# Hybrid pooling and state-space block with convolutional feed-forward layer and final norm

A Trainium2 kernel in Tile, and a series of changes to it. Each change is traced through the code, then its result is given.

The kernel normalises the tokens in six pieces, transposes them through PSUM, and runs pooling, state-space, gate and output projections, followed by a feed-forward layer and a last norm. Operands are split into `hi` and `lo` parts in F32R, and three matmuls per tile accumulate in PSUM; both feed-forward products use a seven-product scheme listed in `ORDER` and `DORDER`. In the last phase each key runs twice, for `h` 0 and 1, stepping `k0` by two over eleven pairs: `s_tile` loads stored activations, `t_make` builds `w_down` pairs in thirteen-buffer tags, and four banks named `acc` collect the sums. `finish` then copies, adds or subtracts the banks into the tiles `x1` and `x2`, and `last_norm` scales and stores them. Waits come from the reads and writes of each tile in code order, a slot passes on when all accesses of its tile are done, and `issue_after` adds issue order only.

## The inputs

The reference program's inputs, by name, type and shape:

~~~text
x_prompt: float32 [1, 2048, 1024]
x_sample: float32 [8, 1, 1024]
state_pool: float32 [1, 8, 15, 512]
state_ssm_re: float32 [1, 8, 32, 64]
state_ssm_im: float32 [1, 8, 32, 64]
state_conv: float32 [1, 8, 2, 2816]
meta_tokens: float32 [16, 1024]
norm1_g: float32 [1, 1024]
w_in: float32 [1, 1024, 3072]
pool_w: float32 [1, 4, 128, 256]
pool_scale: float32 [1, 1024]
ssm_A_re: float32 [1, 32, 64]
ssm_A_im: float32 [1, 32, 64]
ssm_log_dt: float32 [1, 32]
ssm_B_re: float32 [1, 32, 64, 16]
ssm_B_im: float32 [1, 32, 64, 16]
ssm_C_re: float32 [1, 32, 16, 64]
ssm_C_im: float32 [1, 32, 16, 64]
ssm_D: float32 [1, 512]
w_glu: float32 [1, 512, 2048]
w_out: float32 [1, 1024, 1024]
norm2_g: float32 [1, 1024]
w_up: float32 [1, 1024, 5632]
conv_w: float32 [1, 3, 2816]
conv_b: float32 [1, 2816]
w_down: float32 [1, 2816, 1024]
norm_f_g: float32 [1024]
~~~

## The kernel

This version passes the check below. Parts that the changes do not touch are left out, as marked.

~~~python
import math
from contextlib import ExitStack
import concourse.bass as bass
import concourse.tile as tile
from concourse import mybir
from concourse.masks import make_identity
from concourse._compat import with_exitstack
F32 = mybir.dt.float32
F32R = mybir.dt.float32r
BF16 = mybir.dt.bfloat16
I32 = mybir.dt.int32
AF = mybir.ActivationFunctionType
ALU = mybir.AluOpType
MUL, ADD, SUB, MAX = ALU.mult, ALU.add, ALU.subtract, ALU.max
PSUM = bass.MemoryType.PSUM
DRAM = bass.MemoryType.DRAM
P = 128
D = 1024
KT = 8
DFF = 2816
NF = 22
NMETA = 16
NS = 8
EPS = 1e-6
G = 32
TC = 8
NCH = 258
UC = 16 + NCH
YC = 8 + NCH
MAGIC = 12582912.0
PIECES = [(0, 280), (280, 664), (664, 1048), (1048, 1432), (1432, 1816), (1816, 2072)]
PARTS = [(0, 1), (2, 3, 4, 5)]
SKIP = 14
NG = 2072 - SKIP
GP_PIECES = [(0, 266), (266, 650), (650, 1034), (1034, 1418), (1418, 1802), (1802, 2058)]
NH = 344
NSB = 3
NU = 2 * NH * NSB
NT = 1024
WIN = (2, 4, 8, 16)
def _bits(x, n):
    m, e = math.frexp(x)
    return math.ldexp(round(math.ldexp(m, n)), e - n)
# ... lines 44 to 50 left out
def hybrid_kernel(ctx, tc, x_prompt, x_sample, state_pool, state_re, state_im, state_conv, meta,
                  norm1_g, w_in, pool_w, pool_scale, A_re, A_im, log_dt, B_re, B_im, C_re, C_im,
                  ssm_D, w_glu, w_out, norm2_g, w_up, conv_w, conv_b, w_down, norm_f_g,
                  y_p, y_s, pool_p, re_p, im_p, conv_p, pool_s, re_s, im_s, conv_s,
                  dbg=None, stop=None):
    nc = tc.nc
    V, S, T, GP = nc.vector, nc.scalar, nc.tensor, nc.gpsimd
# ... lines 58 to 60 left out
    x_sample = x_sample.rearrange("b o d -> (b o) d")
    w_in, w_glu, w_out, w_up, w_down = w_in[0], w_glu[0], w_out[0], w_up[0], w_down[0]
    pool_w = pool_w[0]
    def pool(name, bufs=1, space=None, side=None):
        kw = dict(name=name, bufs=bufs)
        if space is not None:
            kw["space"] = space
        if side is not None:
            kw["side"] = side
        if space is not DRAM:
            kw["reuse_waits"] = "tile"
        return tc.tile_pool(**kw)
# ... lines 73 to 77 left out
    def bank(tag, name):
        return psum.tile([P, 512], F32, tag=tag, name=name, bufs=4)
    U1 = dram.tile([512, TC, UC], F32, name="U1")
    Y1 = dram.tile([512, TC, YC], F32, name="Y1")
    UP = dram.tile([512, 16 + 2064], F32, name="UP")
    PD = dram.tile([D, NG], F32, name="PD")
    GS = dram.tile([D, NG], F32, name="GS")
    TZ = dram.tile([G, P, P], F32, name="TZ")
    MG = [dram.tile([D, b - a], F32, name=f"MG{j}") for j, (a, b) in enumerate(GP_PIECES)]
    X2D = dram.tile([NG, D], F32, name="X2D")
    H2 = dram.tile([D, NU], F32, name="H2")
    SD = [dram.tile([DFF // 2, n, NT], F32, name=f"SD{i}") for i, n in enumerate((2, 2, 3))]
    ident = const.tile([P, P], F32, name="ident")
    make_identity(nc, ident)
    stT = const.tile([P, NS, 2, NF], F32, name="stT")
    colv = const.tile([P, 112], F32, name="colv")
    c_scale, c_cb, c_cw = 16, 24, 46
    warm = const.tile([P, 1], F32, name="warm")
    S.activation(warm, ident[:, 0:1], AF.Square)
    def col(i):
        return colv[:, i:i + 1]
    def split(raw, hi, lo, eng=None):
        S.copy(hi, raw)
        return (eng or V).tensor_tensor(lo, raw, hi.bitcast(F32), op=SUB)
    def load_w(srcs, name):
        raw = wpool.tile([P, 1024], F32, tag="raw", name=f"raw_{name}", bufs=2)
        hi = wpool.tile([P, 1024], F32R, tag="whi", name=f"whi_{name}", bufs=3)
        lo = wpool.tile([P, 1024], F32R, tag="wlo", name=f"wlo_{name}", bufs=3)
        n = 0
        for a, k, src in srcs:
            c = src.shape[-1]
            dst = raw[:, 0:k * (1024 // k)].rearrange("p (k c) -> p k c", k=k)[:, :, a:a + c]
            dma(dst, src)
        split(raw, hi, lo)
        return hi, lo
    def mm3(ps, wh, wl, xh, xl, start, stop):
        T.matmul(ps, wh, xh, start=start, stop=False)
        T.matmul(ps, wh, xl, start=False, stop=False)
        T.matmul(ps, wl, xh, start=False, stop=stop)
    def rest_parts(x, src, r):
        S.copy(x[:, :, 0:r], src)
        V.tensor_tensor(x[:, :, 32:32 + r], src, x[:, :, 0:r].bitcast(F32), op=SUB)
    def rest_products(ps, x, wh, wl, start, stop):
        if not stop:
            T.matmul(ps[0:64, :], x, wh, start=start, stop=False)
        T.matmul(ps[0:32, :], x[:, 0:32], wl, start=False, stop=False)
        if stop:
            T.matmul(ps[0:64, :], x, wh, start=False, stop=True)
    def rest_add(pl, x, ps, r, name):
        t = pl.tile([32, 512], F32, tag="rest", name=f"rest_{name}", bufs=1)[0:r]
        S.copy(t, ps[32:32 + r, :])
        V.tensor_tensor(x, ps[0:r, :], x, op=ADD)
        V.tensor_tensor(x, t, x, op=ADD)
    def rsqrt(pl, out, ss, n, name):
        v = pl.tile([P, 8], F32, tag="rs_v", name=f"rv_{name}", bufs=2)[:, :n]
        h = pl.tile([P, 8], F32, tag="rs_h", name=f"rh_{name}", bufs=2)[:, :n]
        t = pl.tile([P, 8], F32, tag="rs_t", name=f"rt_{name}", bufs=2)[:, :n]
        iy = pl.tile([P, 8], I32, tag="rs_i", name=f"ri_{name}", bufs=2)[:, :n]
        V.tensor_scalar(v, ss, 1.0 / D, EPS, op0=MUL, op1=ADD)
        V.tensor_scalar(h, v, -0.5, None, op0=MUL)
        V.tensor_scalar(iy, v.bitcast(I32), 1, None, op0=ALU.logical_shift_right)
        V.tensor_scalar(iy, iy, -1.0, float(0x5F3759DF), op0=MUL, op1=ADD)
        y = iy.bitcast(F32)
        for i in range(3):
            V.tensor_tensor(t, y, y, op=MUL)
            V.tensor_tensor(t, t, h, op=MUL)
            V.scalar_tensor_tensor(out if i == 2 else y, t, 1.5, y, op0=ADD, op1=MUL)
    def transpose_split(src, m, hi, lo, off, name):
        for q in range(2):
            ps = bank("B", f"ptr_{name}_{q}")
            v = ps.rearrange("p (k c) -> p k c", k=4)
            for k in range(4):
                kt = 4 * q + k
                T.transpose(v[:, k, 0:m], src[0:m, kt * P:(kt + 1) * P], ident[0:m, 0:m])
            dst = hi[:, 4 * q:4 * q + 4, off:off + m]
            S.copy(dst, v[:, :, 0:m])
            V.tensor_tensor(lo[:, 4 * q:4 * q + 4, off:off + m], v[:, :, 0:m], dst.bitcast(F32), op=SUB)
    gsc = ctx.enter_context(ExitStack())
    h1pool = gsc.enter_context(pool("h1pool"))
# ... lines 157 to 160 left out
    for j, (a, b) in enumerate(PIECES):
        hp = h0pool if j in PARTS[0] else h1pool
        hT.append((hp.tile([P, KT, b - a], F32R, name=f"hTh{j}"), hp.tile([P, KT, b - a], F32R, name=f"hTl{j}")))
    usp = evac.tile([P, 4, NS], F32, name="usp")
    ssum = evac.tile([P, 4, NS], F32, name="ssum")
    psamp = evac.tile([16, 512], F32, name="psamp")
    xctx = ExitStack()
    xpool = xctx.enter_context(pool("xpool", side="right"))
    g1B = xpool.tile([P, D], F32, name="g1B")
    def norm_piece(j):
        a, b = PIECES[j]
        tiles = []
        off = 0
        if j == 0:
            tiles.append((0, 24, None))
            off = 24
        while off < b - a:
            tiles.append((off, P, a + off - 24))
            off += P
        ss = xpool.tile([P, 4], F32, tag="ss", name=f"ss_{j}", bufs=2)
        rs = xpool.tile([P, 4], F32, tag="rs", name=f"rs_{j}", bufs=2)
        xs = []
        if j == 0:
            V.memset(ss[:, 0:1], 1.0)
        for i, (o, m, p0) in enumerate(tiles):
            xt = xpool.tile([P, D], F32, tag="xt", name=f"xt_{j}_{i}", bufs=4)
            if p0 is None:
                dma(xt[0:14, :], meta[0:14, :])
                dma(xt[14:22, :], x_sample)
                dma(xt[22:24, :], meta[14:16, :])
            else:
                dma(xt, x_prompt[p0:p0 + P, :])
            junk = xpool.tile([P, D], BF16, tag="junk", name=f"junk_{j}_{i}", bufs=1)
            S.activation(junk[0:m], xt[0:m], AF.Square, accum_out=ss[0:m, i:i + 1])
            xs.append(xt)
        if j == 0:
            dma(g1B, norm1_g[0].partition_broadcast(P))
        rsqrt(xpool, rs[:, 0:len(tiles)], ss[:, 0:len(tiles)], len(tiles), f"n1_{j}")
        for i, (o, m, p0) in enumerate(tiles):
            xt = xs[i]
            for q in range(2):
                c = slice(512 * q, 512 * (q + 1))
                V.scalar_tensor_tensor(xt[0:m, c], xt[0:m, c], rs[0:m, i:i + 1], g1B[0:m, c], op0=MUL, op1=MUL)
            transpose_split(xt, m, hT[j][0], hT[j][1], o, f"n1_{j}_{i}")
    def proj(ps, w, j, skip=0):
        hi, lo = w
        xh, xl = hT[j]
        n = PIECES[j][1] - PIECES[j][0] - skip
        for kt in range(KT):
            mm3(ps[:, 0:n], hi[:, kt * P:(kt + 1) * P], lo[:, kt * P:(kt + 1) * P],
                xh[:, kt, skip:], xl[:, kt, skip:], kt == 0, kt == KT - 1)
    def w_in_tile(m, name):
        return load_w([(0, KT, w_in[:, m * P:(m + 1) * P].rearrange("(k p) c -> p k c", p=P))], name)
    def u_ssm(m, j, w):
        a, b = PIECES[j]
# ... lines 216 to 218 left out
        us = evac.tile([P, TC * 50], F32, tag="ev", name=f"us_{m}_{j}", bufs=3)
# ... lines 220 to 235 left out
    def u_pool(m, j, w):
# ... lines 237 to 240 left out
        up = evac.tile([P, TC * 50], F32, tag="ev", name=f"up_{m}_{j}", bufs=3)
# ... lines 242 to 263 left out
    vrow = xpool.tile([P, P], F32, tag="sr", name="vrow", bufs=2)
# ... lines 265 to 282 left out
    for r0 in range(0, 352, P):
        n = min(P, 352 - r0)
        sr = xpool.tile([P, P], F32, tag="sr", name=f"sr_{r0}", bufs=2)
# ... lines 286 to 289 left out
    st = xpool.tile([120, 512], F32, name="st")
# ... lines 291 to 309 left out
    def pool_d(g, j):
# ... lines 311 to 314 left out
        ut = gpool.tile([P, 400], F32, tag="ut", name=f"ut_{g}_{j}_{len(hT)}", bufs=2)
# ... lines 316 to 318 left out
        while step < w:
            nxt = gpool.tile([P, 400], F32, tag=f"s{step % 3}", name=f"s_{g}_{j}_{step}", bufs=1)
# ... lines 321 to 324 left out
        d = gpool.tile([P, 384], F32, tag="d", name=f"d_{g}_{j}", bufs=1)
        dh = gpool.tile([P, 384], F32R, tag="dh", name=f"dh_{g}_{j}", bufs=2)
        dl = gpool.tile([P, 384], F32R, tag="dl", name=f"dl_{g}_{j}", bufs=2)
# ... lines 328 to 336 left out
    def gate_pool(g, part):
        pr = gpool.tile([P, 256], F32, tag="pwr", name=f"pwr_{g}_{part}", bufs=1)
        ph = gpool.tile([P, 256], F32R, tag="pwh", name=f"pwh_{g}_{part}", bufs=2)
        pl = gpool.tile([P, 256], F32R, tag="pwl", name=f"pwl_{g}_{part}", bufs=2)
# ... lines 341 to 343 left out
        for j in PARTS[part]:
# ... lines 345 to 347 left out
            for i in range(2):
# ... lines 349 to 353 left out
                sg = evac.tile([P, TC * 50], F32, tag="ev", name=f"sg_{m}_{j}", bufs=3)
# ... lines 355 to 359 left out
    def gate_ssm(m, part):
        w = w_in_tile(16 + m, f"gs{part}_{m}")
        for j in PARTS[part]:
# ... lines 363 to 367 left out
            sg = evac.tile([P, TC * 50], F32, tag="ev", name=f"gs_{m}_{j}", bufs=3)
# ... lines 369 to 373 left out
    X = sset.tile([P, G, 9], F32, name="X")
    Y = sset.tile([P, G, 9], F32, name="Y")
    X2 = sset.tile([P, G, 8], F32, name="X2")
    Y2 = sset.tile([P, G, 8], F32, name="Y2")
    TCt = sset.tile([P, G, 33], F32, name="TCt")
    TSt = sset.tile([P, G, 33], F32, name="TSt")
    R8 = sset.tile([P, G], F32, name="R8")
    HZ = sset.tile([P, 2 * P], F32, name="HZ")
    AH = sset.tile([P, 2 * P], F32, name="AH")
    DI = sset.tile([16, G, 16], F32, name="DI")
    FC = sset.tile([P, G], F32, name="FC")
    SM = sset.tile([P, NS, G], F32, name="SM")
    def ssm_setup():
        tctx = ExitStack()
        tp = tctx.enter_context(pool("tset", side="right"))
        H = 64
        def t32(name):
            return tp.tile([P, G], F32, name=name)
        arow = tp.tile([G, 256], F32, name="arow")
# ... lines 393 to 403 left out
        ei = tp.tile([P, G], I32, name="ei")
        def exp(out, x):
            V.tensor_scalar(x, x, 88.0, -87.0, op0=ALU.min, op1=MAX)
            V.tensor_scalar(ek, x, 1.0 / math.log(2.0), MAGIC, op0=MUL, op1=ADD)
            V.tensor_scalar(ek, ek, MAGIC, None, op0=SUB)
            V.scalar_tensor_tensor(er, ek, -LN2H, x, op0=MUL, op1=ADD)
            V.scalar_tensor_tensor(er, ek, -LN2L, er, op0=MUL, op1=ADD)
            V.tensor_scalar(ep, er, 1.0 / 5040, None, op0=MUL)
            for f in (720, 120, 24, 6, 2, 1):
                V.scalar_tensor_tensor(ep, ep, 1.0 / f, er, op0=ADD, op1=MUL)
            V.tensor_scalar(ek, ek, 127.0, 8388608.0, op0=ADD, op1=MUL)
            V.tensor_copy(ei, ek)
            V.scalar_tensor_tensor(out, ep, 1.0, ei.bitcast(F32), op0=ADD, op1=MUL)
# ... lines 417 to 423 left out
        R = tp.tile([P, G, 9], F32, name="R")
# ... lines 425 to 430 left out
        thr = tp.tile([P, G], F32R, name="thr")
# ... lines 432 to 435 left out
        def frac(x, tmp):
            V.tensor_scalar(tmp, x, MAGIC, None, op0=ADD)
            V.tensor_scalar(tmp, tmp, MAGIC, None, op0=SUB)
            V.tensor_tensor(x, x, tmp, op=SUB)
# ... lines 440 to 453 left out
        mul = tp.tile([P, 42], F32, name="mul")
# ... lines 455 to 460 left out
        hpi = tp.tile([P, 1], F32, name="hpi")
        GP.memset(hpi, math.pi / 2)
        for g0 in range(0, G, 8):
            gs = slice(g0, g0 + 8)
            ta = tp.tile([P, 8, 42], F32, tag="ta", name=f"ta_{g0}")
            tb = tp.tile([P, 8, 42], F32, tag="tb", name=f"tb_{g0}")
            td = tp.tile([P, 8, 42], F32, tag="td", name=f"td_{g0}")
# ... lines 468 to 503 left out
        cr = tp.tile([P, G, 8], F32, tag="ta", name="cr")
        ci = tp.tile([P, G, 8], F32, tag="tb", name="ci")
        ct = tp.tile([P, G, 8], F32, tag="td", name="ct")
# ... lines 507 to 518 left out
        xt_ = tp.tile([P, G, 9], F32, name="xt_")
# ... lines 520 to 523 left out
        hs = tp.tile([P, 2 * P], F32, name="hs")
        for c in range(2):
            rows = slice(c * P, (c + 1) * P)
            h = tp.tile([P, 256], F32, tag="h", name=f"h_{c}")
# ... lines 528 to 538 left out
        def bg(x):
            return x.rearrange("p (b g) -> p b g", b=NS)
# ... lines 541 to 543 left out
        dB = tp.tile([16, 512], F32, name="dB")
# ... lines 545 to 558 left out
    BA = wk.tile([P, G, 16], F32, name="BA")
    BB = wk.tile([P, G, 16], F32, name="BB")
    CA = wk.tile([P, G, 16], F32, name="CA")
    CB = wk.tile([P, G, 16], F32, name="CB")
# ... lines 563 to 565 left out
    for dst, src in ((CA, C_re), (CB, C_im)):
        for q in range(4):
            cr_ = wk.tile([P, UC], F32, tag="u", name=f"crow_{dst.name}_{q}", bufs=3)[:, 0:P]
# ... lines 569 to 574 left out
    def wt(g, shape, tag, bufs=1):
        return wk.tile(shape, F32, tag=tag, name=f"{tag}_{g}", bufs=bufs)
    def outer(g, dst, ca, xa, cb, xb, n, op):
        t = wk.tile([P, 16, 9], F32, tag="t1", name=f"t1_{g}_{dst.name}", bufs=2)[:, :, 0:n]
        GP.tensor_tensor(dst, ca[:, g, :, None].to_broadcast([P, 16, n]), xa[:, None, :].to_broadcast([P, 16, n]), op=MUL)
        GP.tensor_tensor(t, cb[:, g, :, None].to_broadcast([P, 16, n]), xb[:, None, :].to_broadcast([P, 16, n]), op=MUL)
        GP.tensor_tensor(dst, dst, t, op=op)
    def ssm_matrices(g):
        e = wt(g, [P, 16, 9], "e", 3)
        f = wt(g, [P, 16, 8], "f", 2)
        outer(g, f, BA, X2[:, g, :], BB, Y2[:, g, :], 8, ADD)
        outer(g, e, CA, X[:, g, :], CB, Y[:, g, :], 9, ADD)
        held[g] = dict(e=e, f=f)
# ... lines 588 to 628 left out
    def ssm_states(g):
# ... lines 630 to 636 left out
        gb = wt(g, [P, NCH], "gb", 2)
        def turned(dst, x):
            V.tensor_tensor(dst[0:64], x[64:P], si[64:P], op=MUL)
            V.tensor_tensor(dst[64:P], x[0:64], si[0:64], op=MUL)
# ... lines 641 to 652 left out
    def ssm_outputs(g):
        h = held.pop(g)
        py = bank("B", f"pyo_{g}")
        T.matmul(py[:, 0:YC], h["tp"].rearrange("k p t -> k (p t)"), h["u"][:, 8:UC], start=True, stop=False)
        T.matmul(py[:, 0:YC], h["kc"].rearrange("k p t -> k (p t)"), h["gc"][:, 0:YC], start=False, stop=True)
        yo = wt(g, [P, YC], "yo", 2)
        S.copy(yo, py[:, 0:YC])
        nc.scalar.dma_start(Y1[16 * g:16 * g + 16].rearrange("p t c -> (p t) c"), yo)
    STAGES = (ssm_outputs, ssm_states, ssm_tables, ssm_turn, ssm_matrices)
    def ssm_step(i):
        for k, stage in enumerate(STAGES):
            g = i + k - (len(STAGES) - 1)
            if 0 <= g < G:
                stage(g)
    def gate_units():
        for g in range(4):
            yield from gate_pool(g, 1)
        for m in range(8):
            yield from gate_ssm(m, 1)
    n_units, n_steps, done = 64, G + len(STAGES) - 1, 0
    SSM_END = 56
# ... lines 674 to 684 left out
    fr = wk.tile([P, P], F32, tag="sst", name="fr", bufs=3)[0:G]
# ... lines 686 to 688 left out
    for c in range(2):
# ... lines 690 to 692 left out
        sm = wk.tile([P, P], F32, tag="sst", name=f"smo_{c}", bufs=3)
# ... lines 694 to 697 left out
    def col_tiles(j):
        a, b = GP_PIECES[j]
        out = [(0, 10, None)] if j == 0 else []
        o = 10 if j == 0 else 0
        while o < b - a:
            out.append((o, P, a + o - 10))
            o += P
        return out
# ... lines 706 to 709 left out
    z = [(zpool.tile([P, 4, b - a], F32R, name=f"zh{j}"), zpool.tile([P, 4, b - a], F32R, name=f"zl{j}"))
         for j, (a, b) in enumerate(GP_PIECES)]
    def z_piece(j):
# ... lines 713 to 717 left out
        for q in range(2):
            yt = zy.tile([P, 2, TC, 48], F32, tag="yt", name=f"yt_{j}_{q}", bufs=2)
# ... lines 720 to 722 left out
            zf = zy.tile([P, 2, 384], F32, tag="zf", name=f"zf_{j}_{q}", bufs=1 + (j > 1))
            if j == 0:
                yx = zy.tile([P, 2, 10], F32, tag="yx", name=f"yx_{q}", bufs=2)
# ... lines 726 to 734 left out
    def glu_w(i):
        return load_w([(0, 4, w_glu[:, i * P:(i + 1) * P].rearrange("(k p) c -> p k c", p=P)),
                       (P, 4, w_glu[:, D + i * P:D + (i + 1) * P].rearrange("(k p) c -> p k c", p=P))], f"glu{i}")
    def glu(i, w, js):
        wh, wl = w
        for j in js:
            a, b = GP_PIECES[j]
            n = b - a
            gt = zs.tile([P, 384], F32, tag="gt", name=f"gt_{i}_{j}", bufs=3)
            pt = zs.tile([P, 384], F32, tag="pt", name=f"pt_{i}_{j}", bufs=3)
# ... lines 745 to 753 left out
            sg = zs.tile([P, 384], F32, tag="sg", name=f"sgl_{i}_{j}", bufs=2)
            m = zs.tile([P, 384], F32, tag="mm", name=f"mm_{i}_{j}", bufs=2)
# ... lines 756 to 770 left out
    wo_ = [[wo.tile([P, KT, 512], F32R, name=f"wo{n}0") for n in "hl"]]
    wo.tile([P, 64], F32, name="wo_gap")
    wo_.append([wo.tile([P, KT, 512], F32R, name=f"wo{n}1") for n in "hl"])
    def w_out_tile(i):
        raw = zs.tile([P, D], F32, tag="raw", name=f"wor_{i}", bufs=2)
        dma(raw, w_out[i * P:(i + 1) * P, :])
        for h in range(2):
            split(raw[:, 512 * h:512 * (h + 1)], wo_[h][0][:, i, :], wo_[h][1][:, i, :])
# ... lines 779 to 802 left out
    g2B = osc.tile([P, D], F32, name="g2B")
    begun, last_add = [], [None]
    me = osm.tile([P, KT, 64], F32R, name="me")
    V.memset(me.bitcast(F32), 0.0)
    def later(dst, src):
        with tc.issue_after(begun[0]):
            return dma(dst, src)
    def out_products(j):
        a, b = GP_PIECES[j]
        tiles = col_tiles(j)
        ss = osc.tile([P, 4], F32, tag="ss", name=f"oss_{j}", bufs=2)
        rs = osc.tile([P, 4], F32, tag="rs", name=f"ors_{j}", bufs=2)
# ... lines 815 to 817 left out
        for t, (o, r, p0) in enumerate(tiles):
            mt = osm.tile([P, KT, P], F32, tag="mt", name=f"mt_{j}_{t}", bufs=4)
# ... lines 820 to 826 left out
            else:
                mh = osm.tile([P, KT, P], F32R, tag="mh", name=f"mh_{j}_{t}", bufs=2)
                ml = osm.tile([P, KT, P], F32R, tag="ml", name=f"ml_{j}_{t}", bufs=2)
                split(m, mh, ml)
            xt = osc.tile([P, D], F32, tag="x2", name=f"x2_{j}_{t}", bufs=4)
# ... lines 832 to 853 left out
            jk = osc.tile([P, D], BF16, tag="junk", name=f"ojk_{j}_{t}", bufs=1)
            S.activation(jk[0:r], xt[0:r], AF.Square, accum_out=ss[0:r, t:t + 1])
        return ss, rs, x2
    def out_norm(j, ss, rs, x2):
        a = GP_PIECES[j][0]
        tiles = col_tiles(j)
        if j == 0:
            later(g2B, norm2_g[0].partition_broadcast(P))
            zpad = ost.tile([P, KT, NU - NG], F32, name="zpad")
# ... lines 863 to 865 left out
        for t, (o, r, p0) in enumerate(tiles):
            xs = ost.tile([P, D], F32, tag="xs", name=f"xs_{j}_{t}", bufs=1)
            V.scalar_tensor_tensor(xs[0:r], x2[t][0:r], rs[0:r, t:t + 1], g2B[0:r], op0=MUL, op1=MUL)
            ht = ost.tile([P, KT, P], F32, tag="ht", name=f"ht_{j}_{t}", bufs=2)
# ... lines 870 to 883 left out
    hist = upA.tile([P, 2, NF], F32, name="hist")
    gsamp = upA.tile([P, NS, NF], F32, name="gsamp")
    asamp = upA.tile([P, NF, NS], F32, name="asamp")
    def b_tiles(s):
        c0 = 2 * NH * s
        def bt(name):
            return bpool.tile([P, 4, NH], F32, tag="B", name=f"{name}_{s}", bufs=5)
# ... lines 891 to 895 left out
        def sp(key, src):
            i = SLOTS[(7 * s + len(ops)) % 8]
            x = (xe if i == 7 else xc).tile([P, 2, 4, NH], F32R, tag=f"x{i}", name=f"x{key}_{s}", bufs=1)
            split(src, x[:, 0], x[:, 1], GP if s == 0 and key in (2, 5) else V)
            ops[key] = (x[:, 0], x[:, 1])
        GP.tensor_tensor(t, b12, b11, op=SUB)
        GP.tensor_tensor(b12, b22, b12, op=SUB)
        def make(key):
            if key in ops:
                return ops[key]
            if key == 6:
                made.append(V.tensor_tensor(b11, b22, t, op=SUB))
            if key == 4:
                GP.tensor_tensor(b11, b21, b11, op=SUB)
            sp(key, {1: b11, 6: b11, 7: b12, 5: t, 3: b22, 4: b11, 2: b21}[key])
            return ops[key]
        make.made = made
        return make
    def w_ops(s, f):
        r1 = upA.tile([P, KT, P], F32, tag="r", name=f"wr1_{s}_{f}", bufs=4)
        r2 = upA.tile([P, KT, P], F32, tag="r", name=f"wr2_{s}_{f}", bufs=4)
# ... lines 917 to 919 left out
        def sp(key, src):
            hi = fw.tile([P, 4, P], F32R, tag="wh", name=f"wh{key}_{s}_{f}", bufs=9)
            lo = fw.tile([P, 4, P], F32R, tag="wl", name=f"wl{key}_{s}_{f}", bufs=9)
            split(src, hi, lo)
            ops[key] = (hi, lo)
        def st(name):
            return upA.tile([P, 4, P], F32, tag=name, name=f"w{name}_{s}_{f}", bufs=2)
# ... lines 927 to 934 left out
        def make(key):
            if key not in ops:
                sp(key, srcs[key])
            return ops[key]
        return make
    def ft(tag, name, bufs=1):
        return fs.tile([P, NH], F32, tag=tag, name=name, bufs=bufs)
    def up(s, f, X, W):
# ... lines 943 to 945 left out
        for key in ORDER:
            p_ = psum.tile([P, 512], F32, tag="AB"[key % 2], name=f"pu{key}_{nm}", bufs=4)
# ... lines 948 to 950 left out
        g = fs.tile([P, n + 2], F32, tag="g", name=f"g_{nm}", bufs=2)
        v = fs.tile([P, n], F32, tag="v", name=f"v_{nm}", bufs=2)
# ... lines 953 to 966 left out
        c = fs.tile([P, n], F32, tag="c", name=f"c_{nm}", bufs=2)
# ... lines 968 to 970 left out
            def at(i):
                return bass.AP(tensor=g.tensor, offset=g.offset + 6 + i, ap=[list(g.ap[0]), [NH, 2], [1, NH - 8]])
            cv = c.rearrange("p (h c) -> p h c", h=2)[:, :, 8:]
        else:
            def at(i):
                return g[:, i:i + n]
# ... lines 977 to 988 left out
        if s == 0:
            GP.tensor_copy(asamp[:, f, :], c[:, NH:NH + 8])
        inner.append(c)
        if f % 2 == 0:
            return
# ... lines 994 to 999 left out
        def put(i, x):
            GP.dma_start(SD[i][rows, :, q0:q0 + w], x[:, :, o:])
        ce, co = [x.rearrange("p (h c) -> p h c", h=2) for x in (ce, co)]
        e = fe.tile([P, 3, NH], F32, tag="e", name=f"e_{nm}", bufs=1)
# ... lines 1004 to 1011 left out
    ORDER = (1, 2, 6, 5, 3, 7, 4)
    SLOTS = (0, 1, 2, 6, 3, 4, 5, 7)
    def sname(pl, tag, name):
        return pl.tile([P, 4, P], F32, tag=tag, name=name, bufs=2).rearrange("p a b -> p (a b)").bitcast(F32R)
    DPROD = {1: ((0, 0), ((0, 0),)), 2: ((1, 0), ((1, 0),)), 6: ((2, 1), ((1, 1), (0, 1), (0, 0))), 5: ((2, 0), ((0, 1), (0, 0))),
             3: ((2, 2), ((1, 1),)), 7: ((0, 1), ((1, 1), (0, 1))), 4: ((1, 1), ((1, 1), (0, 1), (0, 0), (1, 0)))}
    SIGNS = {6: (SUB, ADD), 5: (SUB,), 7: (SUB,), 4: (SUB, ADD, SUB)}
    def t_tile(key, kp, hi, lo, pl=None):
        raws = []
        for n, (kr, h) in enumerate(DPROD[key][1]):
            raw = (pl or dt).tile([P, 4, P] if pl else [P, 512], F32, tag="S3" if pl else "tr", name=f"tr_{key}_{kp}_{n}", bufs=2 if pl else 6)
            if pl:
                raw = raw.rearrange("p a b -> p (a b)")
            f = 2 * kp + kr
            dma(raw, w_down[f * P:(f + 1) * P, h * 512:(h + 1) * 512])
            raws.append(raw)
        for n, op in enumerate(SIGNS.get(key, ())):
            GP.tensor_tensor(raws[0], raws[0], raws[n + 1], op=op)
        split(raws[0], hi, lo)
        return hi, lo
    def s_tile(key, h, k0):
        i, part = DPROD[key][0]
        nm = f"{key}_{h}_{k0}"
        m = min(2, NF // 2 - k0)
        raw = upA.tile([P, KT, P], F32, tag="r", name=f"sr_{nm}", bufs=4).rearrange("p (k a) b -> p k (a b)", k=2)[:, 0:m]
        hi = dpre.tile([P, 2, 512], F32R, tag="hi", name=f"sh_{nm}", bufs=3)[:, 0:m]
        lo = dpre.tile([P, 2, 512], F32R, tag="lo", name=f"sl_{nm}", bufs=3)[:, 0:m]
        ins = dma(raw, SD[i][k0 * P:(k0 + m) * P, part, h * 512:(h + 1) * 512].rearrange("(k p) c -> p k c", p=P)).ins
        for k in range(m):
            split(raw[:, k], hi[:, k], lo[:, k])
        return hi, lo, ins
    for j in range(4):
        out_norm(j, *out_products(j))
# ... lines 1045 to 1049 left out
    xc = lctx.enter_context(pool("xc"))
    with tc.high_priority(offset=120):
        for key in ORDER[:3]:
            mk(key)
    tc.add_manual_dep(last_add[0].ins, mk.made[0].ins.name,
                      mybir.DependencyInfo(mybir.DependencyClass.NoSync, mybir.DependencyReason.DATA),
                      reason="the next phase's first operands do not wait behind the last sum")
    pctx.close()
    fw = lctx.enter_context(pool("fw"))
    with tc.high_priority(offset=120):
        for key in ORDER[:3]:
            mw(key)
# ... lines 1062 to 1068 left out
    for s in range(NSB):
        if s:
            mk = b_tiles(s)
        X = {}
        for f in range(NF):
            if s or f:
                mw = w_ops(s, f)
            W = {}
            for key in ORDER:
                if f == 0:
                    X[key] = mk(key)
                W[key] = mw(key)
            if s == NSB - 1 and f == 0:
                bctx.close()
                dpre = fctx.enter_context(pool("dpre", side="right"))
            if s == NSB - 1 and f == NF - 1:
                s_first = s_tile(1, 0, 0)
                t_first = [t_tile(1, 0, sname(upA, "S2", "th_0"), sname(upA, "S4", "tl_0"), upA),
                           t_tile(1, 1, sname(upA, "S2", "th_1"), sname(upA, "S4", "tl_1"), upA)]
            up(s, f, X, W)
    for q in range(2):
# ... lines 1090 to 1100 left out
    lctx.close()
    dctx = ExitStack()
    ds_ = dctx.enter_context(pool("ds"))
    dt = dctx.enter_context(pool("dt"))
    gfB = ds_.tile([P, D], F32, name="gfB")
    x1 = [ds_.tile([P, D], F32, name=f"x1_{q}") for q in range(8)]
    x2 = [ds_.tile([P, D], F32, name=f"x2_{q}") for q in range(8)]
    L, R = slice(0, 512), slice(512, D)
    ss = [[[ds_.tile([P, 5], F32, name=f"dss_{r}_{h}_{c}") for c in range(2)] for h in range(2)] for r in range(2)]
    for r in range(2):
        for h in range(2):
            for c in range(2):
                V.memset(ss[r][h][c], 1.0)
    def token_parts(r, q):
        out = []
        starts = (0, 336, 680, NT)
        first = ((0, 672, 1360), (336, 1016, 1704))[r]
        for s in range(NSB):
            a, b = max(q * P, starts[s]), min((q + 1) * P, starts[s + 1])
            if a < b:
                out.append((a - q * P, b - q * P, first[s] + a - starts[s]))
        return out
    def residual(dst, r, q, c):
        for a, b, p in token_parts(r, q):
            dma(dst[a:b], X2D[10 + p:10 + p + b - a, c])
    def half_sum(x, s):
        jk = ds_.tile([P, 512], BF16, tag="junk", name="djk", bufs=1)
        r = x.shape[0]
        S.activation(jk[0:r], x, AF.Square, accum_out=s)
    def last_norm(tiles, s0, s1, name, scaled=False):
        n = len(tiles)
        rs = ds_.tile([P, 5], F32, tag="rs", name=f"drs_{name}", bufs=2)
        V.tensor_tensor(s0, s0, s1, op=ADD)
        rsqrt(ds_, rs[:, 0:n], s0, n, f"nf_{name}")
        for j, (x, r, dst) in enumerate(tiles):
            if scaled and j % 2:
                S.activation(x[0:r], x[0:r], AF.Copy, scale=rs[0:r, j:j + 1])
            elif scaled:
                V.tensor_scalar(x[0:r], x[0:r], rs[0:r, j:j + 1], None, op0=MUL)
            else:
                V.scalar_tensor_tensor(x[0:r], x[0:r], rs[0:r, j:j + 1], gfB[0:r], op0=MUL, op1=MUL)
            for a, b, d in dst:
                dma(d, x[a:b])
    def outputs(r, q):
        return [(a, b, y_p[0, p:p + b - a, :]) for a, b, p in token_parts(r, q)]
    xs = ds_.tile([NS, D], F32, name="xsamp")
    se = ds_.tile([P, NF, 64], F32R, name="se")
    def samples_add(ae, cols, name):
        t = ds_.tile([32, 512], F32, tag="rest", name=f"rest_{name}", bufs=1)[0:NS]
        S.copy(t, ae[32:32 + NS, :])
        V.tensor_tensor(t, ae[0:NS, :], t, op=ADD)
        for c in cols:
            V.tensor_tensor(xs[:, c], t, xs[:, c], op=ADD)
    SAMPLES = {1: (0, (L, R)), 2: (1, (L,)), 5: (0, (R,)), 3: (1, (R,))}
    DORDER = (1, 2, 6, 5, 3, 7, 4)
    NP = NF // 2
    tops = {}
    def t_make(key, kp):
        if (key, kp) not in tops:
            tops[key, kp] = t_tile(key, kp, *[dt.tile([P, 512], F32R, tag=f"t{n}", name=f"t{n}_{key}_{kp}", bufs=13) for n in "hl"])
    def finish(key, h, j, acc):
        q = 4 * h + j
        a, b = x1[q], x2[q]
        if key == 1:
            S.copy(b[:, L], acc)
            V.tensor_tensor(a[:, L], acc, a[:, L], op=ADD)
        elif key == 2:
            V.tensor_tensor(a[:, L], acc, a[:, L], op=ADD)
            half_sum(a[:, L], ss[0][h][0][:, j:j + 1])
        elif key == 6:
            V.tensor_tensor(b[:, L], acc, b[:, L], op=ADD)
            GP.tensor_tensor(a[:, R], a[:, R], b[:, L], op=ADD)
        elif key == 5:
            V.tensor_tensor(a[:, R], acc, a[:, R], op=ADD)
            V.tensor_tensor(b[:, R], acc, b[:, R], op=ADD)
        elif key == 3:
            V.tensor_tensor(a[:, R], acc, a[:, R], op=ADD)
            half_sum(a[:, R], ss[0][h][1][:, j:j + 1])
        elif key == 7:
            V.tensor_tensor(b[:, L], acc, b[:, L], op=ADD)
            GP.tensor_tensor(b[:, R], b[:, R], b[:, L], op=ADD)
            half_sum(b[:, R], ss[1][h][1][:, j:j + 1])
            xr = ds_.tile([P, 512], F32, tag="xr", name=f"xr_{q}", bufs=2)
            residual(xr, 1, q, L)
            GP.tensor_tensor(b[:, L], b[:, L], xr, op=ADD)
            if h == 1:
                GP.tensor_tensor(b[:, R], b[:, R], gfB[:, R], op=MUL)
        else:
            V.tensor_tensor(b[:, L], b[:, L], acc, op=SUB)
            half_sum(b[:, L], ss[1][h][0][:, j:j + 1])
            if h == 1:
                GP.tensor_tensor(b[:, L], b[:, L], gfB[:, L], op=MUL)
    for k in range(2):
        tops[1, k] = t_first[k]
    for n, key in enumerate(DORDER):
        for h in range(2):
            acc = [bank("AB"[h], f"pd_{key}_{h}_{j}") for j in range(4)]
            last = (key, h) == (DORDER[-1], 1)
            ae = bank("B", f"pde_{key}") if h == 0 and key in SAMPLES else None
            ops = []
            for k0 in range(0, NP, 2):
                ks = range(k0, min(k0 + 2, NP))
                if h == 0:
                    for k in ks:
                        t_make(key, k)
                elif n + 1 < len(DORDER) and k0 % 4 == 0:
                    t_make(DORDER[n + 1], k0 // 2)
                    t_make(DORDER[n + 1], k0 // 2 + 1)
                sh, sl, ins = s_first if (key, h, k0) == (1, 0, 0) else s_tile(key, h, k0)
                for k in ks:
                    ops.append((k, sh[:, k - k0], sl[:, k - k0]))
                def products(j, k, xh, xl):
                    c = slice(j * P, (j + 1) * P)
                    th, tl = tops[key, k]
                    T.matmul(acc[j], xh[:, c], th, start=k == 0, stop=False)
                    T.matmul(acc[j], xh[:, c], tl, start=False, stop=False)
                    T.matmul(acc[j], xl[:, c], th, start=False, stop=k == NP - 1)
                if not (last and k0 >= NP - 3):
                    for o in ops:
                        for j in range(4):
                            products(j, *o)
                    if ae is not None:
                        if key != 1:
                            rests = [o[0] for o in ops]
                        else:
                            rests = (range(0, 4), range(4, 8), range(8, NP))[k0 // 2 - 3] if k0 > 4 else ()
                        for k in rests:
                            rest_products(ae, se[:, 2 * k + SAMPLES[key][0], :], *tops[key, k], k == 0, k == NP - 1)
                    ops = []
                if (key, h) == (1, 0):
                    if k0 == 0:
                        V.memset(se.bitcast(F32), 0.0)
                        rest_parts(se, asamp, NS)
                    with tc.issue_after(ins):
                        if k0 in (4, 6):
                            for q in range(2 * k0 - 8, 2 * k0 - 4):
                                residual(x1[q], 0, q, slice(0, D))
                        if k0 == 6:
                            dma(xs, X2D[0:NS, :])
                        if k0 == 8:
                            dma(gfB, norm_f_g.partition_broadcast(P))
                if (key, h) == (2, 0) and k0 in (4, 6, 8, 10):
                    with tc.issue_after(ins):
                        for q in range(k0 - 4, k0 - 2):
                            residual(x2[q][:, R], 1, q, R)
            for j in range(4):
                for o in ops:
                    products(j, *o)
                finish(key, h, j, acc[j])
            if ae is not None:
                samples_add(ae, SAMPLES[key][1], f"{key}")
            if key == 3:
                tiles = [(x1[4 * h + j], P, outputs(0, 4 * h + j)) for j in range(4)]
                if h == 0:
                    for c, cols in enumerate((L, R)):
                        half_sum(xs[:, cols], ss[0][0][c][0:NS, 4:5])
                    tiles.append((xs, NS, [(0, NS, y_s.rearrange("b o d -> (b o) d"))]))
                m = len(tiles)
                last_norm(tiles, ss[0][h][0][:, 0:m], ss[0][h][1][:, 0:m], f"0_{h}")
            if key == 4:
                tiles = [(x2[4 * h + j], P, outputs(1, 4 * h + j)) for j in range(4)]
                for j in range(0, 4, 4 - 2 * h):
                    e = slice(j, j + 4 - 2 * h)
                    last_norm(tiles[e], ss[1][h][0][:, e], ss[1][h][1][:, e], f"1_{h}_{j}", scaled=h == 1)
    dctx.close()
    fctx.close()
_INS = ['x_prompt', 'x_sample', 'state_pool', 'state_ssm_re', 'state_ssm_im', 'state_conv', 'meta_tokens',
        'norm1_g', 'w_in', 'pool_w', 'pool_scale', 'ssm_A_re', 'ssm_A_im', 'ssm_log_dt', 'ssm_B_re', 'ssm_B_im',
        'ssm_C_re', 'ssm_C_im', 'ssm_D', 'w_glu', 'w_out', 'norm2_g', 'w_up', 'conv_w', 'conv_b', 'w_down', 'norm_f_g']
_OUTS = [(1, 2048, 1024), (8, 1, 1024), (1, 1, 15, 512), (1, 1, 32, 64), (1, 1, 32, 64), (1, 1, 2, 2816),
         (1, 8, 15, 512), (1, 8, 32, 64), (1, 8, 32, 64), (1, 8, 2, 2816)]
def kernel(**inputs):
# ... lines 1273 to 1279 left out
    for name in _INS:
        a = _np.ascontiguousarray(inputs[name])
        arrays[f"in_{name}_dram"] = a
        args.append(nc.dram_tensor(f"in_{name}_dram", a.shape, _mybir.dt.from_np(a.dtype), kind="ExternalInput").ap())
    for i, shape in enumerate(_OUTS):
        args.append(nc.dram_tensor(f"out_{i}_dram", shape, F32, kind="ExternalOutput").ap())
    with _tile.TileContext(nc, schedule_with_timeline_sim=True) as tc:
        hybrid_kernel(tc, *args)
    r = _run(nc, [arrays], core_ids=[0])
    return tuple(r.results[0][f"out_{i}_dram"] for i in range(len(_OUTS)))
~~~

## The check

Each version is built for the chip and then run in the instruction-level simulator with its race detector on. The run must end, and the outputs must be finite and agree with the reference within bounds. A version can fail by a data race (a PSUM bank conflict among them), a semaphore race, a deadlock, NaN or inf, wrong values, a read of memory that it has not written, or a refusal by the build. The simulator fills memory that was never written with NaN and refuses most reads of bytes that still belong to an earlier tile. Tile gives a tile its slot at its first write; tiles of one tag take their slots in the order in which the code first writes them, while other ready work may be reordered; a deadlock over slots is found when the kernel is built.

## Change 1, to the kernel above

~~~diff
--- before.py
+++ after.py
@@ -1219,13 +1219,9 @@
                     for o in ops:
                         for j in range(4):
                             products(j, *o)
-                    if ae is not None:
-                        if key != 1:
-                            rests = [o[0] for o in ops]
-                        else:
-                            rests = (range(0, 4), range(4, 8), range(8, NP))[k0 // 2 - 3] if k0 > 4 else ()
-                        for k in rests:
-                            rest_products(ae, se[:, 2 * k + SAMPLES[key][0], :], *tops[key, k], k == 0, k == NP - 1)
+                        if ae is not None:
+                            f = 2 * o[0] + SAMPLES[key][0]
+                            rest_products(ae, se[:, f, :], *tops[key, o[0]], o[0] == 0, o[0] == NP - 1)
                     ops = []
                 if (key, h) == (1, 0):
                     if k0 == 0:
~~~

The change issues `rest_products` for each `k` directly after that `k`'s `products`, for every key in `SAMPLES`, replacing the per-step `rests` lists and the later schedule used for key 1. Two things are to be checked: whether `se` is written by `V.memset` and `rest_parts` before any matmul reads it, and whether each `ae` group still receives every `k` once, with its start first and its stop last.

The printed writers of `se` are `V.memset(se.bitcast(F32), 0.0)` and `rest_parts(se, asamp, NS)`. Both stand under `if (key, h) == (1, 0):` with `k0 == 0`, below the block that the diff edits. In that same step `ops` holds k = 0 and k = 1, and `ae` is a bank because key 1 is in `SAMPLES`. The new lines therefore call `rest_products` on `se[:, 0, :]` and `se[:, 2, :]` before the memset is traced. No write exists for these matmuls to wait on, and `se` gets its slot only at the memset. TensorE reads bytes that still belong to earlier tiles, which the simulator refuses.

The `ae` group by itself is well formed. `ks` yields 0 to 10 once each, the start falls at k = 0, the stop at k = 10, and `last` is false for every key in `SAMPLES`. Its first two members nevertheless multiply foreign bytes, so a chip would also add garbage to the sample rows.

Verdict: it reads memory that it has not written, or goes out of bounds.

Result: the version read memory that it had not written, or went out of bounds.

~~~text
RuntimeError: Attempt to read data for sbuf tensor se_22280 (id: 3473) accessed memory that's potentially conflicting with
  - x1_2_18724 (line 898, id: 2850)
~~~

## Change 2, to the kernel above

~~~diff
--- before.py
+++ after.py
@@ -1015,6 +1015,7 @@
         return pl.tile([P, 4, P], F32, tag=tag, name=name, bufs=2).rearrange("p a b -> p (a b)").bitcast(F32R)
     DPROD = {1: ((0, 0), ((0, 0),)), 2: ((1, 0), ((1, 0),)), 6: ((2, 1), ((1, 1), (0, 1), (0, 0))), 5: ((2, 0), ((0, 1), (0, 0))),
              3: ((2, 2), ((1, 1),)), 7: ((0, 1), ((1, 1), (0, 1))), 4: ((1, 1), ((1, 1), (0, 1), (0, 0), (1, 0)))}
+    t_last = [None]
     SIGNS = {6: (SUB, ADD), 5: (SUB,), 7: (SUB,), 4: (SUB, ADD, SUB)}
     def t_tile(key, kp, hi, lo, pl=None):
         raws = []
@@ -1023,7 +1024,7 @@
             if pl:
                 raw = raw.rearrange("p a b -> p (a b)")
             f = 2 * kp + kr
-            dma(raw, w_down[f * P:(f + 1) * P, h * 512:(h + 1) * 512])
+            t_last[0] = dma(raw, w_down[f * P:(f + 1) * P, h * 512:(h + 1) * 512]).ins
             raws.append(raw)
         for n, op in enumerate(SIGNS.get(key, ())):
             GP.tensor_tensor(raws[0], raws[0], raws[n + 1], op=op)
@@ -1100,8 +1101,17 @@
     dma(conv_p[0, 0].rearrange("k (f p) -> (k f) p", p=P), so[0:44, 0:P])
     lctx.close()
     dctx = ExitStack()
+    dt = dctx.enter_context(pool("dt"))
+    tops = {}
+    def t_make(key, kp):
+        if (key, kp) not in tops:
+            tops[key, kp] = t_tile(key, kp, *[dt.tile([P, 512], F32R, tag=f"t{n}", name=f"t{n}_{key}_{kp}", bufs=13) for n in "hl"],
+                                   upA if (key, kp) in ((1, 2), (1, 3)) else None)
+    for k in range(2):
+        tops[1, k] = t_first[k]
+    for k in range(2, 6):
+        t_make(1, k)
     ds_ = dctx.enter_context(pool("ds"))
-    dt = dctx.enter_context(pool("dt"))
     gfB = ds_.tile([P, D], F32, name="gfB")
     x1 = [ds_.tile([P, D], F32, name=f"x1_{q}") for q in range(8)]
     x2 = [ds_.tile([P, D], F32, name=f"x2_{q}") for q in range(8)]
@@ -1154,10 +1164,6 @@
     SAMPLES = {1: (0, (L, R)), 2: (1, (L,)), 5: (0, (R,)), 3: (1, (R,))}
     DORDER = (1, 2, 6, 5, 3, 7, 4)
     NP = NF // 2
-    tops = {}
-    def t_make(key, kp):
-        if (key, kp) not in tops:
-            tops[key, kp] = t_tile(key, kp, *[dt.tile([P, 512], F32R, tag=f"t{n}", name=f"t{n}_{key}_{kp}", bufs=13) for n in "hl"])
     def finish(key, h, j, acc):
         q = 4 * h + j
         a, b = x1[q], x2[q]
@@ -1231,13 +1237,14 @@
                     if k0 == 0:
                         V.memset(se.bitcast(F32), 0.0)
                         rest_parts(se, asamp, NS)
-                    with tc.issue_after(ins):
-                        if k0 in (4, 6):
-                            for q in range(2 * k0 - 8, 2 * k0 - 4):
+                if key == 1 and k0 in ((8, 10), (0, 2, 4))[h]:
+                    with tc.issue_after(t_last[0] if h == 0 else ins):
+                        if k0 in (8, 10, 2, 4):
+                            for q in range({8: 0, 10: 2, 2: 4, 4: 6}[k0], {8: 2, 10: 4, 2: 6, 4: 8}[k0]):
                                 residual(x1[q], 0, q, slice(0, D))
-                        if k0 == 6:
+                        if k0 == 8:
                             dma(xs, X2D[0:NS, :])
-                        if k0 == 8:
+                        if k0 == 0:
                             dma(gfB, norm_f_g.partition_broadcast(P))
                 if (key, h) == (2, 0) and k0 in (4, 6, 8, 10):
                     with tc.issue_after(ins):
~~~

The change opens `dt` before `ds_`, builds key 1's pairs 2 to 5 early, two through `upA`, and moves the loads of `x1`, `xs` and `gfB` to later steps. Two things are to be checked: whether `x1`, `xs` and `gfB` are each fully loaded before `finish`, `samples_add` or `last_norm` reads them, and whether the early `t_tile` calls obtain `S3`, `th` and `tl` slots without a circular wait.

With h = 0 the new guard loads `x1[0]`, `x1[1]` and `xs` at step 8, and `x1[2]`, `x1[3]` at step 10. With h = 1 it loads `gfB` at step 0, `x1[4]`, `x1[5]` at step 2 and `x1[6]`, `x1[7]` at step 4. `finish(1, h, j, ...)` reads `x1[4 * h + j]` after the `k0` loop of its own h, and `samples_add` reads `xs` after that of h = 0. `gfB` is first read under key 3. Every load precedes its reader in the code, so each reader waits. `t_last[0]` is a `w_down` load traced earlier in the same step and depends on none of them.

`S3` has two buffers; the splits of `t_first` end their use before pairs 2 and 3 take them. `th` and `tl` have 13 each. Key 1 takes nine, pairs 2 to 10, and key 2's pairs 0 to 3 take four. Pairs (2, 4) and (2, 5), traced at h = 1, step 8, need the buffers of (1, 2) and (1, 3), last read at h = 1, step 2. Later keys repeat this with eleven pairs, always behind steps traced earlier.

Verdict: it passes the check.

Result: the version passed the check.

## Change 3, on top of change 2

~~~diff
--- before.py
+++ after.py
@@ -139,8 +139,11 @@
         V.tensor_scalar(iy, iy, -1.0, float(0x5F3759DF), op0=MUL, op1=ADD)
         y = iy.bitcast(F32)
         for i in range(3):
-            V.tensor_tensor(t, y, y, op=MUL)
-            V.tensor_tensor(t, t, h, op=MUL)
+            if n == 1:
+                V.scalar_tensor_tensor(t, y, h, y, op0=MUL, op1=MUL)
+            else:
+                V.tensor_tensor(t, y, y, op=MUL)
+                V.tensor_tensor(t, t, h, op=MUL)
             V.scalar_tensor_tensor(out if i == 2 else y, t, 1.5, y, op0=ADD, op1=MUL)
     def transpose_split(src, m, hi, lo, off, name):
         for q in range(2):
@@ -179,10 +182,12 @@
             off += P
         ss = xpool.tile([P, 4], F32, tag="ss", name=f"ss_{j}", bufs=2)
         rs = xpool.tile([P, 4], F32, tag="rs", name=f"rs_{j}", bufs=2)
-        xs = []
         if j == 0:
             V.memset(ss[:, 0:1], 1.0)
+            tiles = [tiles[1], tiles[0], tiles[2]]
+        xs = []
         for i, (o, m, p0) in enumerate(tiles):
+            i = (1, 0, 2)[i] if j == 0 else i
             xt = xpool.tile([P, D], F32, tag="xt", name=f"xt_{j}_{i}", bufs=4)
             if p0 is None:
                 dma(xt[0:14, :], meta[0:14, :])
@@ -190,14 +195,17 @@
                 dma(xt[22:24, :], meta[14:16, :])
             else:
                 dma(xt, x_prompt[p0:p0 + P, :])
+            xs.append((i, xt))
+        for (o, m, p0), (i, xt) in zip(tiles, xs):
             junk = xpool.tile([P, D], BF16, tag="junk", name=f"junk_{j}_{i}", bufs=1)
             S.activation(junk[0:m], xt[0:m], AF.Square, accum_out=ss[0:m, i:i + 1])
-            xs.append(xt)
+            if j == 0:
+                rsqrt(xpool, rs[:, i:i + 1], ss[:, i:i + 1], 1, f"n1_{j}_{i}")
         if j == 0:
             dma(g1B, norm1_g[0].partition_broadcast(P))
-        rsqrt(xpool, rs[:, 0:len(tiles)], ss[:, 0:len(tiles)], len(tiles), f"n1_{j}")
-        for i, (o, m, p0) in enumerate(tiles):
-            xt = xs[i]
+        else:
+            rsqrt(xpool, rs[:, 0:len(tiles)], ss[:, 0:len(tiles)], len(tiles), f"n1_{j}")
+        for (o, m, p0), (i, xt) in zip(tiles, xs):
             for q in range(2):
                 c = slice(512 * q, 512 * (q + 1))
                 V.scalar_tensor_tensor(xt[0:m, c], xt[0:m, c], rs[0:m, i:i + 1], g1B[0:m, c], op0=MUL, op1=MUL)
@@ -1196,8 +1204,6 @@
             half_sum(b[:, L], ss[1][h][0][:, j:j + 1])
             if h == 1:
                 GP.tensor_tensor(b[:, L], b[:, L], gfB[:, L], op=MUL)
-    for k in range(2):
-        tops[1, k] = t_first[k]
     for n, key in enumerate(DORDER):
         for h in range(2):
             acc = [bank("AB"[h], f"pd_{key}_{h}_{j}") for j in range(4)]
~~~

The change runs piece 0's `rsqrt` per tile in swapped order with a fused multiply for `n == 1`, issues loads before squares, and deletes the later assignment of `t_first` into `tops`. Two things are to be checked: whether three single-column `rsqrt` calls work with two-buffer scratch tags and matching `ss` and `rs` columns, and whether `tops[1, 0]` and `tops[1, 1]` hold `t_first` when `products` reads them.

Each of the three calls `rsqrt(xpool, rs[:, i:i + 1], ss[:, i:i + 1], 1, ...)` takes one buffer of `rs_v`, `rs_h`, `rs_t` and `rs_i`, which have two. The third call needs the first call's buffers. The first call's operations read only its own `ss` column and scratch, and none waits for the third, so its buffers come free. The swapped order 24, 0, 152 meets `(1, 0, 2)[i]`, so the offsets keep columns 1, 0 and 2, and `xs` carries `(i, xt)` to the scaling loop. Column 0 is prefilled by the memset; columns 1 and 2 get 128 rows each. The fused line gives `(y * h) * y` with `h` as one value per partition.

`tops = {}` now stands once, right after `dt` is opened, and the loop behind it stores `t_first[0]` and `t_first[1]`. `t_make` writes only `if (key, kp) not in tops`, so step 0 of key 1 leaves both entries alone. The early calls through `upA` take `S3`, while the two pairs sit in `S2` and `S4`, so `products` reads them intact.

Verdict: it passes the check.

Result: the version passed the check.

## Change 4, to the kernel above

~~~diff
--- before.py
+++ after.py
@@ -1015,6 +1015,7 @@
         return pl.tile([P, 4, P], F32, tag=tag, name=name, bufs=2).rearrange("p a b -> p (a b)").bitcast(F32R)
     DPROD = {1: ((0, 0), ((0, 0),)), 2: ((1, 0), ((1, 0),)), 6: ((2, 1), ((1, 1), (0, 1), (0, 0))), 5: ((2, 0), ((0, 1), (0, 0))),
              3: ((2, 2), ((1, 1),)), 7: ((0, 1), ((1, 1), (0, 1))), 4: ((1, 1), ((1, 1), (0, 1), (0, 0), (1, 0)))}
+    t_last = [None]
     SIGNS = {6: (SUB, ADD), 5: (SUB,), 7: (SUB,), 4: (SUB, ADD, SUB)}
     def t_tile(key, kp, hi, lo, pl=None):
         raws = []
@@ -1023,7 +1024,7 @@
             if pl:
                 raw = raw.rearrange("p a b -> p (a b)")
             f = 2 * kp + kr
-            dma(raw, w_down[f * P:(f + 1) * P, h * 512:(h + 1) * 512])
+            t_last[0] = dma(raw, w_down[f * P:(f + 1) * P, h * 512:(h + 1) * 512]).ins
             raws.append(raw)
         for n, op in enumerate(SIGNS.get(key, ())):
             GP.tensor_tensor(raws[0], raws[0], raws[n + 1], op=op)
@@ -1100,8 +1101,17 @@
     dma(conv_p[0, 0].rearrange("k (f p) -> (k f) p", p=P), so[0:44, 0:P])
     lctx.close()
     dctx = ExitStack()
+    dt = dctx.enter_context(pool("dt"))
+    tops = {}
+    def t_make(key, kp):
+        if (key, kp) not in tops:
+            tops[key, kp] = t_tile(key, kp, *[dt.tile([P, 512], F32R, tag=f"t{n}", name=f"t{n}_{key}_{kp}", bufs=13) for n in "hl"],
+                                   upA if (key, kp) in ((1, 2), (1, 3)) else None)
+    for k in range(2):
+        tops[1, k] = t_first[k]
+    for k in range(2, 6):
+        t_make(1, k)
     ds_ = dctx.enter_context(pool("ds"))
-    dt = dctx.enter_context(pool("dt"))
     gfB = ds_.tile([P, D], F32, name="gfB")
     x1 = [ds_.tile([P, D], F32, name=f"x1_{q}") for q in range(8)]
     x2 = [ds_.tile([P, D], F32, name=f"x2_{q}") for q in range(8)]
@@ -1154,10 +1164,6 @@
     SAMPLES = {1: (0, (L, R)), 2: (1, (L,)), 5: (0, (R,)), 3: (1, (R,))}
     DORDER = (1, 2, 6, 5, 3, 7, 4)
     NP = NF // 2
-    tops = {}
-    def t_make(key, kp):
-        if (key, kp) not in tops:
-            tops[key, kp] = t_tile(key, kp, *[dt.tile([P, 512], F32R, tag=f"t{n}", name=f"t{n}_{key}_{kp}", bufs=13) for n in "hl"])
     def finish(key, h, j, acc):
         q = 4 * h + j
         a, b = x1[q], x2[q]
@@ -1190,8 +1196,6 @@
             half_sum(b[:, L], ss[1][h][0][:, j:j + 1])
             if h == 1:
                 GP.tensor_tensor(b[:, L], b[:, L], gfB[:, L], op=MUL)
-    for k in range(2):
-        tops[1, k] = t_first[k]
     for n, key in enumerate(DORDER):
         for h in range(2):
             acc = [bank("AB"[h], f"pd_{key}_{h}_{j}") for j in range(4)]
~~~

The change opens `dt` before `ds_`, moves `tops` and `t_make` up with the `t_first` entries, and builds key 1's pairs 2 to 5 there, two through `upA`. Two things are to be checked: whether the early `t_tile` calls obtain `S3`, `tr`, `th` and `tl` slots without a circular wait, and whether `tops` holds the right `w_down` pair for every `k` of key 1.

`S3` has two buffers, used by the raw loads of `t_first`. Their `split` calls are traced inside the up loop, so pairs 2 and 3 can take the buffers after those reads. Pairs 4 and 5 take two of six `tr` buffers, freed by their own splits. `th` and `tl` hold 13: pairs 2 to 10 of key 1 take nine, and (2, 0) to (2, 3) take four. (2, 4) and (2, 5) come at h = 1, step 8, and need the buffers of (1, 2) and (1, 3), last read at h = 1, step 2. From there each key adds eleven pairs, and each request waits only on work traced earlier. `dt` and `ds_` both open after `lctx.close()`, so their sum is unchanged.

For key 1, `DPROD` has the single term `(0, 0)`, so pair k loads rows `2 * k * P` onward, columns 0 to 511. The early loop stores pairs 0 and 1, the early calls pairs 2 to 5, and steps 6, 8 and 10 pairs 6 to 10. The `not in tops` test keeps the earlier ones, so all eleven are right.

Verdict: it passes the check.

Result: the version passed the check.

## Change 5, to the kernel above

~~~diff
--- before.py
+++ after.py
@@ -1015,6 +1015,7 @@
         return pl.tile([P, 4, P], F32, tag=tag, name=name, bufs=2).rearrange("p a b -> p (a b)").bitcast(F32R)
     DPROD = {1: ((0, 0), ((0, 0),)), 2: ((1, 0), ((1, 0),)), 6: ((2, 1), ((1, 1), (0, 1), (0, 0))), 5: ((2, 0), ((0, 1), (0, 0))),
              3: ((2, 2), ((1, 1),)), 7: ((0, 1), ((1, 1), (0, 1))), 4: ((1, 1), ((1, 1), (0, 1), (0, 0), (1, 0)))}
+    t_last = [None]
     SIGNS = {6: (SUB, ADD), 5: (SUB,), 7: (SUB,), 4: (SUB, ADD, SUB)}
     def t_tile(key, kp, hi, lo, pl=None):
         raws = []
@@ -1023,7 +1024,7 @@
             if pl:
                 raw = raw.rearrange("p a b -> p (a b)")
             f = 2 * kp + kr
-            dma(raw, w_down[f * P:(f + 1) * P, h * 512:(h + 1) * 512])
+            t_last[0] = dma(raw, w_down[f * P:(f + 1) * P, h * 512:(h + 1) * 512]).ins
             raws.append(raw)
         for n, op in enumerate(SIGNS.get(key, ())):
             GP.tensor_tensor(raws[0], raws[0], raws[n + 1], op=op)
@@ -1190,8 +1191,6 @@
             half_sum(b[:, L], ss[1][h][0][:, j:j + 1])
             if h == 1:
                 GP.tensor_tensor(b[:, L], b[:, L], gfB[:, L], op=MUL)
-    for k in range(2):
-        tops[1, k] = t_first[k]
     for n, key in enumerate(DORDER):
         for h in range(2):
             acc = [bank("AB"[h], f"pd_{key}_{h}_{j}") for j in range(4)]
~~~

The change records the last `w_down` load in `t_last` and deletes the loop that places the two `t_first` pairs into `tops`. Two things are to be checked: whether `tops[1, 0]` and `tops[1, 1]` exist with correct contents before `products` reads them, and whether the thirteen `th` and `tl` buffers suffice for the pairs `t_make` then allocates for keys 1 and 2 without a circular wait.

`tops` now starts empty. At key 1, h = 0, `k0` = 0, the lines `for k in ks:` and `t_make(key, k)` run before `products`, so (1, 0) and (1, 1) are built there in `dt`. `DPROD[1]` has the one term `(0, 0)`, giving `f = 2 * kp`: the same `w_down` rows and columns that the two `t_first` calls load, passed through the same `split`. The `t_first` tiles are now read by no matmul, which holds nothing up. `t_last` is stored and read by no line.

Key 1 now takes eleven of the 13 buffers in `th` and `tl`. At h = 1, step 0, (2, 0) and (2, 1) take the last two. At step 4, (2, 2) and (2, 3) need those of (1, 0) and (1, 1), last read at h = 1, step 0. At step 8, (2, 4) and (2, 5) need those of (1, 2) and (1, 3), last read at step 2. Pairs 6 to 10 of key 2 follow after key 1 has ended. Later keys advance by eleven in the same pattern, so no request waits on a later line.

Verdict: it passes the check.

Result: the version passed the check.

## Change 6, on top of change 4

~~~diff
--- before.py
+++ after.py
@@ -1015,7 +1015,6 @@
         return pl.tile([P, 4, P], F32, tag=tag, name=name, bufs=2).rearrange("p a b -> p (a b)").bitcast(F32R)
     DPROD = {1: ((0, 0), ((0, 0),)), 2: ((1, 0), ((1, 0),)), 6: ((2, 1), ((1, 1), (0, 1), (0, 0))), 5: ((2, 0), ((0, 1), (0, 0))),
              3: ((2, 2), ((1, 1),)), 7: ((0, 1), ((1, 1), (0, 1))), 4: ((1, 1), ((1, 1), (0, 1), (0, 0), (1, 0)))}
-    t_last = [None]
     SIGNS = {6: (SUB, ADD), 5: (SUB,), 7: (SUB,), 4: (SUB, ADD, SUB)}
     def t_tile(key, kp, hi, lo, pl=None):
         raws = []
@@ -1024,7 +1023,7 @@
             if pl:
                 raw = raw.rearrange("p a b -> p (a b)")
             f = 2 * kp + kr
-            t_last[0] = dma(raw, w_down[f * P:(f + 1) * P, h * 512:(h + 1) * 512]).ins
+            dma(raw, w_down[f * P:(f + 1) * P, h * 512:(h + 1) * 512])
             raws.append(raw)
         for n, op in enumerate(SIGNS.get(key, ())):
             GP.tensor_tensor(raws[0], raws[0], raws[n + 1], op=op)
@@ -1164,6 +1163,10 @@
     SAMPLES = {1: (0, (L, R)), 2: (1, (L,)), 5: (0, (R,)), 3: (1, (R,))}
     DORDER = (1, 2, 6, 5, 3, 7, 4)
     NP = NF // 2
+    tops = {}
+    def t_make(key, kp):
+        if (key, kp) not in tops:
+            tops[key, kp] = t_tile(key, kp, *[dt.tile([P, 512], F32R, tag=f"t{n}", name=f"t{n}_{key}_{kp}", bufs=13) for n in "hl"])
     def finish(key, h, j, acc):
         q = 4 * h + j
         a, b = x1[q], x2[q]
@@ -1196,6 +1199,8 @@
             half_sum(b[:, L], ss[1][h][0][:, j:j + 1])
             if h == 1:
                 GP.tensor_tensor(b[:, L], b[:, L], gfB[:, L], op=MUL)
+    for k in range(2):
+        tops[1, k] = t_first[k]
     for n, key in enumerate(DORDER):
         for h in range(2):
             acc = [bank("AB"[h], f"pd_{key}_{h}_{j}") for j in range(4)]
~~~

The change drops `t_last` and defines `tops`, `t_make` and the `t_first` entries a second time before the `DORDER` loop, while the early definitions and calls remain. Two things are to be checked: whether the new `tops` supplies the right pair for every `k` of key 1, and whether `th` and `tl` slots held by the early pairs are released so that later `t_make` calls cannot deadlock.

The second `tops = {}` rebinds the variable that `products` and the new `t_make` both read. The loop after it stores the `t_first` pairs as (1, 0) and (1, 1). Pairs 2 to 5 are absent from the new dictionary, so steps 2 and 4 of key 1 build them again, and steps 6, 8 and 10 build 6 to 10. Each loads `w_down` rows `2 * kp * P` onward, columns 0 to 511, before the step's `products`. All eleven pairs are right.

The early pairs 2 to 5 hold four of the 13 `th` and `tl` buffers. Their only accesses are the copy and the subtraction in `split`; no matmul reads them, so they are released early. With those four released, key 1's nine new pairs and (2, 0) to (2, 3), traced at h = 1, steps 0 and 4, together fit the 13 buffers. (2, 4) and (2, 5), at step 8, need the buffers of the rebuilt (1, 2) and (1, 3), last read at h = 1, step 2. Each later key adds eleven and waits only on earlier lines, so no circle forms.

Verdict: it passes the check.

Result: the version passed the check.
